# A change to a kernel

A Trainium2 kernel in Tile. Each change is traced through the code before it is run; then its result is given, and at the end why.

## The inputs

From the reference program:

~~~python
D_MODEL = 1024
BATCH = 1
SEQ = 512
DEPTH = 1
RET_HEADS = 8
RET_DK = 128
RET_DV = 256
RET_CHUNK = 128
ROPE_BASE = 10000.0
CONV_CH = D_MODEL
CONV_WIDTH = 31
D_FF = 2816
LN_EPS = 1e-5
QK_W = RET_HEADS * RET_DK
V_W = RET_HEADS * RET_DV
SPLIT_POINTS = tuple(int(p) for p in np.cumsum([QK_W, QK_W, V_W, V_W, CONV_CH, CONV_CH, D_MODEL]))
IN_W = 2 * QK_W + 2 * V_W + 2 * CONV_CH + 2 * D_MODEL
kernel_name = "hybrid_retention_conformer_macaron_deepnorm"
_first_inputs = setup_inputs
_narrow_inputs = setup_inputs
~~~

The reference program's inputs, by name, type and shape:

~~~text
x: float32 [1, 512, 1024]
ffn1_w_gate: float32 [1, 1024, 2816]
ffn1_w_up: float32 [1, 1024, 2816]
ffn1_w_down: float32 [1, 2816, 1024]
ln1_g: float32 [1, 1024]
ln1_b: float32 [1, 1024]
w_in: float32 [1, 1024, 10240]
b_in: float32 [1, 10240]
ret_gn_g: float32 [1, 2048]
conv_k: float32 [1, 31, 1, 1024]
conv_b: float32 [1, 1024]
conv_ln_g: float32 [1, 1024]
conv_ln_b: float32 [1, 1024]
w_ret_o: float32 [1, 2048, 1024]
w_conv_o: float32 [1, 1024, 1024]
w_out: float32 [1, 1024, 1024]
ln2_g: float32 [1, 1024]
ln2_b: float32 [1, 1024]
ffn2_w_gate: float32 [1, 1024, 2816]
ffn2_w_up: float32 [1, 1024, 2816]
ffn2_w_down: float32 [1, 2816, 1024]
ln3_g: float32 [1, 1024]
ln3_b: float32 [1, 1024]
~~~

## The kernel

This version passes the check below.

~~~python
from contextlib import ExitStack
import concourse.bass as bass
import concourse.tile as tile
from concourse import mybir
from concourse.masks import make_identity
from concourse._compat import with_exitstack
F32 = mybir.dt.float32
F32R = mybir.dt.float32r
AF = mybir.ActivationFunctionType
ALU = mybir.AluOpType
PSUM = bass.MemoryType.PSUM
DRAM = bass.MemoryType.DRAM
P = 128
S = 512
D = 1024
FF = 2816
H = 8
KD = D // P
ST = S // P
NF = FF // P
TAPS = 31
PAD = TAPS - 1
EPS = 1e-5
ALPHA = 2.0 ** 0.25
KR = 4
C_BIN = 0
C_CK = C_BIN + 80
C_CB = C_CK + 8 * TAPS
C_CG = C_CB + 8
C_CLB = C_CG + 8
C_GN = C_CLB + 8
NV = C_GN + 16
T_Q, T_K, T_V, T_G, T_A, T_B, T_R, T_C = 0, 8, 16, 32, 48, 56, 64, 72
@with_exitstack
def block_kernel(ctx, tc, ap, out):
    nc = tc.nc
    const = ctx.enter_context(tc.tile_pool(name="const", bufs=1))
    wpool = ctx.enter_context(tc.tile_pool(name="wpool", bufs=4))
    xpool = ctx.enter_context(tc.tile_pool(name="xpool", bufs=1))
    psum = ctx.enter_context(tc.tile_pool(name="psum", bufs=4, space=PSUM))
    dram = ctx.enter_context(tc.tile_pool(name="dram", bufs=1, space=DRAM))
    def pair():
        return psum.tile([P, 1024], F32, name="ps", tag="ps")
    def split(hi, lo, src):
        nc.scalar.copy(hi, src)
        nc.vector.tensor_tensor(lo, src, hi.bitcast(F32), op=ALU.subtract)
    def load_unit(src):
        raw = wpool.tile([P, 2048], F32, name="raw", tag="raw", bufs=2)
        nc.sync.dma_start(raw, src)
        parts = []
        for i in range(2):
            hi = wpool.tile([P, 1024], F32R, name="whi", tag="whi")
            lo = wpool.tile([P, 1024], F32R, name="wlo", tag="wlo")
            split(hi, lo, raw[:, i * 1024:(i + 1) * 1024])
            parts.append((hi, lo))
        return parts
    def mm3(ps, w, x, wsl, xsl, first, last):
        (wh, wl), (xh, xl) = w, x
        nc.tensor.matmul(ps, wh[wsl], xh[xsl], start=first, stop=False)
        nc.tensor.matmul(ps, wh[wsl], xl[xsl], start=False, stop=False)
        nc.tensor.matmul(ps, wl[wsl], xh[xsl], start=False, stop=last)
    xh = xpool.tile([P, KD, S], F32R, name="xh")
    xl = xpool.tile([P, KD, S], F32R, name="xl")
    vec = const.tile([P, NV], F32, name="vec")
    ident = const.tile([P, P], F32, name="ident")
    make_identity(nc, ident)
    mhalf = const.tile([P, ST], F32, name="mhalf")
    nc.gpsimd.memset(mhalf, -0.5)
    scratch1 = dram.tile([ST, P, D], F32, name="scratch1")
    scratch2 = dram.tile([ST, P, D], F32, name="scratch2")
    def vcol(i):
        return vec[:, i:i + 1]
    def feat_proj(ps, w, col):
        for k in range(KD):
            sl = (slice(None), slice(col + k * P, col + (k + 1) * P))
            mm3(ps, w, (xh, xl), sl, (slice(None), k, slice(None)), k == 0, k == KD - 1)
    def layer_norm(lnp, acc, res, res_scale, eps, row, dst, transposed):
        gb = lnp.tile([P, D], F32, name="ln_g", tag="ln_g")
        bb = lnp.tile([P, D], F32, name="ln_b", tag="ln_b")
        nc.sync.dma_start(gb, ap["ln"][row:row + 1, :].partition_broadcast(P))
        nc.sync.dma_start(bb, ap["ln"][row + 1:row + 2, :].partition_broadcast(P))
        for st in range(ST):
            r = lnp.tile([P, D], F32, name="ln_r", tag="ln_r", bufs=2)
            nc.sync.dma_start(r, res[st])
            y = lnp.tile([P, D], F32, name="ln_y", tag="ln_y", bufs=2)
            tot = lnp.tile([P, 1], F32, name="ln_s", tag="ln_s", bufs=4)
            nc.vector.scalar_tensor_tensor(y, r, res_scale, acc[st], op0=ALU.mult, op1=ALU.add, accum_out=tot)
            nmu = lnp.tile([P, 1], F32, name="ln_m", tag="ln_m", bufs=4)
            nc.vector.tensor_scalar_mul(nmu, tot, -1.0 / D)
            ssq = lnp.tile([P, 1], F32, name="ln_q", tag="ln_q", bufs=4)
            nc.scalar.activation(r, y, AF.Square, bias=nmu, accum_out=ssq)
            var = lnp.tile([P, 1], F32, name="ln_v", tag="ln_v", bufs=4)
            nc.vector.tensor_scalar(var, ssq, 1.0 / D, eps, op0=ALU.mult, op1=ALU.add)
            rstd = lnp.tile([P, 1], F32, name="ln_i", tag="ln_i", bufs=4)
            nc.gpsimd.tensor_tensor(rstd, var, mhalf[:, 0:1], op=ALU.pow)
            nc.vector.scalar_tensor_tensor(y, y, nmu, gb, op0=ALU.add, op1=ALU.mult)
            nc.vector.scalar_tensor_tensor(y, y, rstd, bb, op0=ALU.mult, op1=ALU.add)
            nc.sync.dma_start(dst[st], y)
            if transposed:
                tp = pair()
                for k in range(KD):
                    nc.tensor.transpose(tp[:, k * P:(k + 1) * P], y[:, k * P:(k + 1) * P], ident)
                tp3 = tp.rearrange("p (k s) -> p k s", s=P)
                sl = slice(st * P, (st + 1) * P)
                split(xh[:, :, sl], xl[:, :, sl], tp3)
    def token_proj(nk, parts_of, w_of):
        acc = [pair() for _ in range(ST)]
        def step(k, st, a, w):
            (ah, al), (wh, wl) = a, w
            sl = slice(st * P, (st + 1) * P)
            for x, ws in ((ah, (wh, wl)), (al, (wh,))):
                for wi, wx in enumerate(ws):
                    for hf in range(2):
                        nc.tensor.matmul(
                            acc[st][:, hf * 512:(hf + 1) * 512], x[:, sl], wx[:, hf * 512:(hf + 1) * 512],
                            start=(k == 0 and x is ah and wi == 0),
                            stop=(k == nk - 1 and x is al),
                        )
        for k in range(nk - KR):
            a, w = parts_of(k), w_of(k)
            for st in range(ST):
                step(k, st, a, w)
        tail = [(k, parts_of(k), w_of(k)) for k in range(nk - KR, nk)]
        for st in range(ST):
            for k, a, w in tail:
                step(k, st, a, w)
        return acc
    def unit_rows(dr):
        cache = {}
        def get(k):
            if k // 2 not in cache:
                cache[k // 2] = load_unit(dr[k // 2])
            return cache[k // 2][k % 2]
        return get
    def ffn(w_gu, w_dn, res, row, dst, transposed):
        with tc.tile_pool(name="ffn", bufs=2) as fp:
            h = [fp.tile([P, S], F32, name=f"h{ft}", tag="h", bufs=NF) for ft in range(NF)]
            for ft in range(NF):
                g_w, u_w = load_unit(w_gu[ft])
                ps = pair()
                feat_proj(ps[:, :S], g_w, 0)
                feat_proj(ps[:, S:], u_w, 0)
                sg = fp.tile([P, S], F32, name="sg")
                nc.scalar.activation(sg, ps[:, :S], AF.Silu)
                nc.vector.tensor_tensor(h[ft], ps[:, S:], sg, op=ALU.mult)
            def parts_of(k):
                hh = fp.tile([P, S], F32R, name="hh", bufs=KR + 1)
                hl = fp.tile([P, S], F32R, name="hl", bufs=KR + 1)
                split(hh, hl, h[k])
                return hh, hl
            acc = token_proj(NF, parts_of, unit_rows(w_dn))
            layer_norm(fp, acc, res, 2.0 * ALPHA, 4.0 * EPS, row, dst, transposed)
    with tc.tile_pool(name="xin", bufs=KD) as xp:
        for k in range(KD):
            xr = xp.tile([P, S], F32, name="xr")
            nc.sync.dma_start(xr, ap["xT"][:, k, :])
            split(xh[:, k, :], xl[:, k, :], xr)
    nc.sync.dma_start(vec, ap["vec"])
    ffn(ap["w1gu"], ap["w1dn"], ap["x"], 0, scratch1, True)
    w_in = ap["w_in"]
    with ExitStack() as mix:
        mp = mix.enter_context(tc.tile_pool(name="mix", bufs=1))
        cv = mp.tile([P, KD, S], F32, name="cv")
        def tok():
            return mp.tile([P, S], F32, name="z", tag="z", bufs=16)
        z = []
        with ExitStack() as hd:
            hp_ = hd.enter_context(tc.tile_pool(name="heads", bufs=1))
            cs = hp_.tile([P, 2, S], F32, name="cs")
            nc.sync.dma_start(cs, ap["cs"])
            conv_todo = []
            def conv_gen(i, up):
                c = cv[:, i, :]
                nc.vector.tensor_scalar(c, up[:, 0:S], vcol(C_CK + i * TAPS), vcol(C_CB + i), op0=ALU.mult, op1=ALU.add)
                for t in range(1, TAPS):
                    yield
                    nc.vector.scalar_tensor_tensor(c, up[:, t:t + S], vcol(C_CK + i * TAPS + t), c, op0=ALU.mult, op1=ALU.add)
            def conv_some(n):
                while n > 0 and conv_todo:
                    try:
                        next(conv_todo[0])
                    except StopIteration:
                        conv_todo.pop(0)
                    n -= 1
            for i in range(KD):
                b_w, a_w = load_unit(w_in[i])
                ps = pair()
                feat_proj(ps[:, :S], b_w, 0)
                feat_proj(ps[:, S:], a_w, 0)
                sgb = hp_.tile([P, S], F32, name="sgb", tag="t1", bufs=2)
                nc.scalar.activation(sgb, ps[:, :S], AF.Sigmoid, bias=vcol(C_BIN + T_B + i))
                up = hp_.tile([P, PAD + S], F32, name="up", bufs=3)
                nc.gpsimd.memset(up[:, :PAD], 0.0)
                nc.vector.scalar_tensor_tensor(up[:, PAD:], ps[:, S:], vcol(C_BIN + T_A + i), sgb, op0=ALU.add, op1=ALU.mult)
                conv_todo.append(conv_gen(i, up))
                conv_some(10)
            for hp in range(H // 2):
                base = 8 + 6 * hp
                qk = []
                for which, t0 in enumerate((T_Q, T_K)):
                    ws = load_unit(w_in[base + which])
                    ps = pair()
                    for j in range(2):
                        feat_proj(ps[:, j * S:(j + 1) * S], ws[j], 0)
                    for j in range(2):
                        pj = ps[:, j * S:(j + 1) * S]
                        bcol = C_BIN + t0 + 2 * hp + j
                        rc = hp_.tile([P, S], F32, name="rc", tag="t1", bufs=2)
                        rs = hp_.tile([P, S], F32, name="rs", tag="t2", bufs=2)
                        nc.scalar.activation(rs[0:64], pj[64:128], AF.Identity, bias=vec[64:128, bcol:bcol + 1])
                        nc.scalar.activation(rs[64:128], pj[0:64], AF.Identity, bias=vec[0:64, bcol:bcol + 1])
                        nc.vector.scalar_tensor_tensor(rc, pj, vcol(bcol), cs[:, 0, :], op0=ALU.add, op1=ALU.mult)
                        nc.vector.tensor_tensor(rs, rs, cs[:, 1, :], op=ALU.mult)
                        nc.vector.tensor_tensor(rc, rc, rs, op=ALU.add)
                        rh = hp_.tile([P, S], F32R, name="rh", tag="rh", bufs=4)
                        rl = hp_.tile([P, S], F32R, name="rl", tag="rl", bufs=4)
                        split(rh, rl, rc)
                        qk.append((rh, rl))
                    conv_some(10)
                bv = hp_.tile([P, 512], F32, name="bv", bufs=1)
                nc.sync.dma_start(bv, ap["b_v"][hp:hp + 1, :].partition_broadcast(P))
                vps = [pair(), pair()]
                for kk in range(2):
                    ws = load_unit(w_in[base + 2 + kk])
                    for k4 in range(4):
                        k = kk * 4 + k4
                        wh, wl = ws[k4 // 2]
                        csl = slice((k4 % 2) * 512, (k4 % 2) * 512 + 512)
                        for st in range(ST):
                            o = vps[st // 2][:, (st % 2) * 512:(st % 2) * 512 + 512]
                            ssl = slice(st * P, (st + 1) * P)
                            nc.tensor.matmul(o, xh[:, k, ssl], wh[:, csl], start=(k == 0), stop=False)
                            nc.tensor.matmul(o, xh[:, k, ssl], wl[:, csl], start=False, stop=False)
                            nc.tensor.matmul(o, xl[:, k, ssl], wh[:, csl], start=False, stop=(k == KD - 1))
                    conv_some(10)
                v = []
                for st in range(ST):
                    o = vps[st // 2][:, (st % 2) * 512:(st % 2) * 512 + 512]
                    vf = hp_.tile([P, 512], F32, name="vf", tag="t1", bufs=2)
                    nc.vector.tensor_tensor(vf, o, bv, op=ALU.add)
                    vh = hp_.tile([P, 512], F32R, name="vh", tag="vh", bufs=4)
                    vl = hp_.tile([P, 512], F32R, name="vl", tag="vl", bufs=4)
                    split(vh, vl, vf)
                    v.append((vh, vl))
                sg = []
                for kk in range(2):
                    ws = load_unit(w_in[base + 4 + kk])
                    ps = pair()
                    for j in range(2):
                        feat_proj(ps[:, j * S:(j + 1) * S], ws[j], 0)
                    for j in range(2):
                        g = hp_.tile([P, S], F32, name="g", tag="g", bufs=4)
                        nc.scalar.activation(g, ps[:, j * S:(j + 1) * S], AF.Silu, bias=vcol(C_BIN + T_G + 4 * hp + 2 * kk + j))
                        sg.append(g)
                    conv_some(10)
                for j in range(2):
                    hh = 2 * hp + j
                    q, k_ = qk[j], qk[2 + j]
                    mask = hp_.tile([P, S], F32, name="mask", bufs=1)
                    nc.sync.dma_start(mask, ap["mask"][hh])
                    ph = hp_.tile([P, 1280], F32R, name="ph")
                    pl = hp_.tile([P, 1280], F32R, name="pl")
                    off, offs = 0, []
                    for jj in range(2):
                        ps = pair()
                        for jb in (2 * jj, 2 * jj + 1):
                            n = S - jb * P
                            o = ps[:, (jb % 2) * 512:(jb % 2) * 512 + n]
                            mm3(o, k_, q, (slice(None), slice(jb * P, (jb + 1) * P)), (slice(None), slice(jb * P, S)), True, True)
                            pf = hp_.tile([P, S], F32, name="pf", tag="t2", bufs=2)
                            nc.vector.tensor_tensor(pf[:, :n], o, mask[:, :n], op=ALU.mult)
                            split(ph[:, off:off + n], pl[:, off:off + n], pf[:, :n])
                            offs.append(off)
                            off += n
                    rp = pair()
                    stats = hp_.tile([P, ST, 6], F32, name="gst", bufs=2)
                    mv = hp_.tile([P, ST, 2], F32, name="gmv", bufs=2)
                    for ib in range(ST):
                        o = rp[:, ib * 256:(ib + 1) * 256]
                        for jb in range(ib + 1):
                            psl = (slice(None), slice(offs[jb] + (ib - jb) * P, offs[jb] + (ib - jb + 1) * P))
                            mm3(o, (ph, pl), v[jb], psl, (slice(None), slice(j * 256, (j + 1) * 256)), jb == 0, jb == ib)
                        nc.vector.bn_stats(stats[:, ib, :], o)
                        nc.vector.bn_aggr(mv[:, ib, :], stats[:, ib, :])
                    rstd = hp_.tile([P, ST], F32, name="grs", bufs=2)
                    nmr = hp_.tile([P, ST], F32, name="gnm", bufs=2)
                    nc.vector.tensor_scalar_add(rstd, mv[:, :, 1], EPS)
                    nc.gpsimd.tensor_tensor(rstd, rstd, mhalf, op=ALU.pow)
                    nc.vector.scalar_tensor_tensor(nmr, mv[:, :, 0], -1.0, rstd, op0=ALU.mult, op1=ALU.mult)
                    rn = hp_.tile([P, ST, 256], F32, name="rn", bufs=1)
                    for ib in range(ST):
                        nc.scalar.activation(rn[:, ib, :], rp[:, ib * 256:(ib + 1) * 256], AF.Identity,
                                             bias=nmr[:, ib:ib + 1], scale=rstd[:, ib:ib + 1])
                    tp = pair()
                    for e in range(2):
                        for ib in range(ST):
                            nc.tensor.transpose(tp[:, e * 512 + ib * P:e * 512 + (ib + 1) * P], rn[:, ib, e * P:(e + 1) * P], ident)
                    for e in range(2):
                        i = 2 * hh + e
                        z.append(tok())
                        nc.vector.scalar_tensor_tensor(z[i], tp[:, e * 512:(e + 1) * 512], vcol(C_GN + i), sg[2 * j + e], op0=ALU.mult, op1=ALU.mult)
                    conv_some(10)
            conv_some(10 ** 6)
        lp = mix.enter_context(tc.tile_pool(name="late", bufs=1))
        acc = [pair() for _ in range(4)]
        w_of = unit_rows(ap["w_ret"])
        for k in range(16):
            zh = lp.tile([P, S], F32R, name="zh", bufs=2)
            zl = lp.tile([P, S], F32R, name="zl", bufs=2)
            split(zh, zl, z[k])
            w = w_of(k)
            for dt in range(KD):
                mm3(acc[dt // 2][:, (dt % 2) * 512:(dt % 2) * 512 + 512], w, (zh, zl),
                    (slice(None), slice(dt * P, (dt + 1) * P)), (slice(None), slice(None)), k == 0, k == 15)
        rt = [tok() for _ in range(KD)]
        for i in range(KD):
            nc.scalar.copy(rt[i], acc[i // 2][:, (i % 2) * S:(i % 2) * S + S])
        stats = lp.tile([P, ST, 2, 6], F32, name="cst")
        mv = lp.tile([P, ST, 2], F32, name="cmv")
        for st in range(ST):
            tp = pair()
            for i in range(KD):
                nc.tensor.transpose(tp[:, i * P:(i + 1) * P], cv[:, i, st * P:(st + 1) * P], ident)
            for hf in range(2):
                nc.vector.bn_stats(stats[:, st, hf, :], tp[:, hf * 512:(hf + 1) * 512])
            nc.vector.bn_aggr(mv[:, st, :], stats[:, st, :, :])
        rstd = lp.tile([P, ST], F32, name="crs")
        nc.vector.tensor_scalar_add(rstd, mv[:, :, 1], EPS)
        nc.gpsimd.tensor_tensor(rstd, rstd, mhalf, op=ALU.pow)
        bc = lp.tile([P, 2, ST, P], F32, name="cbc", tag="ln_y", bufs=2)
        nc.vector.tensor_copy(bc[:, 0], mv[:, :, 0:1].to_broadcast([P, ST, P]))
        nc.vector.tensor_copy(bc[:, 1], rstd.unsqueeze(2).to_broadcast([P, ST, P]))
        mr = pair()
        for a in range(2):
            for st in range(ST):
                nc.tensor.transpose(mr[:, a * 512 + st * P:a * 512 + (st + 1) * P], bc[:, a, st, :], ident)
        ch = lp.tile([P, KD, S], F32R, name="ch")
        cl = lp.tile([P, KD, S], F32R, name="cl")
        for i in range(KD):
            c = cv[:, i, :]
            nc.vector.tensor_tensor(c, c, mr[:, :512], op=ALU.subtract)
            nc.vector.tensor_tensor(c, c, mr[:, 512:], op=ALU.mult)
            nc.scalar.activation(c, c, AF.Silu, bias=vcol(C_CLB + i), scale=vcol(C_CG + i))
            split(ch[:, i, :], cl[:, i, :], c)
        sc = [tok() for _ in range(KD)]
        for i in range(KD):
            ws = load_unit(w_in[32 + i])
            ps = pair()
            feat_proj(ps[:, :S], ws[0], 0)
            feat_proj(ps[:, S:], ws[1], 0)
            sr = lp.tile([P, S], F32, name="sr", bufs=2)
            nc.scalar.activation(sr, ps[:, :S], AF.Sigmoid, bias=vcol(C_BIN + T_R + i))
            nc.scalar.activation(sc[i], ps[:, S:], AF.Sigmoid, bias=vcol(C_BIN + T_C + i))
            nc.vector.tensor_tensor(rt[i], rt[i], sr, op=ALU.mult)
        m = []
        for u in range(4):
            ws = load_unit(ap["w_conv"][u])
            ps = pair()
            for j in range(2):
                i = 2 * u + j
                o = ps[:, j * S:(j + 1) * S]
                for k in range(KD):
                    mm3(o, ws[j], (ch, cl), (slice(None), slice(k * P, (k + 1) * P)), (slice(None), k, slice(None)), k == 0, k == KD - 1)
                mf = lp.tile([P, S], F32, name="mf", tag="sr", bufs=2)
                nc.vector.tensor_tensor(mf, o, sc[i], op=ALU.mult)
                nc.vector.tensor_tensor(mf, mf, rt[i], op=ALU.add)
                m.append((xh[:, i, :], xl[:, i, :]))
                split(*m[i], mf)
        acc = token_proj(KD, lambda k: m[k], unit_rows(ap["w_out"]))
        layer_norm(lp, acc, scratch1, ALPHA, EPS, 2, scratch2, True)
    ffn(ap["w2gu"], ap["w2dn"], scratch2, 4, out, False)
_OUT_SHAPE = (1, S, D)
def _constants(np):
    f = np.float32
    half = P // 2
    freqs = (f(10000.0) ** (-(np.arange(half, dtype=f) / f(half)))).astype(f)
    ang = (np.arange(S, dtype=f)[:, None] * freqs[None, :]).astype(f)
    cos = np.cos(ang.astype(np.float64)).astype(f).T
    sin = np.sin(ang.astype(np.float64)).astype(f).T
    cs = np.stack([np.concatenate([cos, cos]), np.concatenate([-sin, sin])], axis=1)
    log_g = np.log(f(1.0) - np.exp2(f(-5.0) - np.arange(H, dtype=f)).astype(f)).astype(np.float64)
    diff = np.arange(S)[None, :] - np.arange(P)[:, None]
    mask = np.where(diff[None] >= 0, np.exp(np.maximum(diff, 0)[None] * log_g[:, None, None]), 0.0) * P ** -0.5
    return np.ascontiguousarray(cs, f), np.ascontiguousarray(mask, f)
def _layout(np, i):
    def feat(w, n):
        kt = w.shape[0] // P
        return w.reshape(kt, P, n, P).transpose(2, 1, 0, 3).reshape(n, P, kt * P)
    def rows(w):
        return w.reshape(-1, 2, P, D).transpose(0, 2, 1, 3).reshape(-1, P, 2 * D)
    def two(a, b):
        return np.concatenate([a, b], axis=2)
    o = {}
    x = i["x"][0]
    o["x"] = x.reshape(ST, P, D)
    o["xT"] = x.T.reshape(KD, P, S).transpose(1, 0, 2)
    for n in ("1", "2"):
        o[f"w{n}gu"] = two(feat(i[f"ffn{n}_w_gate"][0], NF), feat(i[f"ffn{n}_w_up"][0], NF))
        o[f"w{n}dn"] = rows(i[f"ffn{n}_w_down"][0])
    w = i["w_in"][0]
    t = feat(w, 80)
    units = [two(t[T_B:T_B + 8], t[T_A:T_A + 8])]
    wv = w[:, T_V * P:T_G * P].reshape(2, 4, P, 4, 512)
    for hp in range(H // 2):
        for t0 in (T_Q + 2 * hp, T_K + 2 * hp):
            units.append(two(t[t0:t0 + 1], t[t0 + 1:t0 + 2]))
        units.append(wv[:, :, :, hp, :].transpose(0, 2, 1, 3).reshape(2, P, 2048))
        for t0 in (T_G + 4 * hp, T_G + 4 * hp + 2):
            units.append(two(t[t0:t0 + 1], t[t0 + 1:t0 + 2]))
    units.append(two(t[T_R:T_R + 8], t[T_C:T_C + 8]))
    o["w_in"] = np.concatenate(units)
    o["w_ret"] = rows(i["w_ret_o"][0])
    c = feat(i["w_conv_o"][0], 8)
    o["w_conv"] = two(c[0::2], c[1::2])
    o["w_out"] = rows(i["w_out"][0])
    b = i["b_in"][0]
    o["b_v"] = b[T_V * P:T_G * P].reshape(4, 512)
    ck = i["conv_k"][0][:, 0, :].T.reshape(8, P, TAPS).transpose(1, 0, 2).reshape(P, 8 * TAPS)
    o["vec"] = np.concatenate(
        [b.reshape(80, P).T, ck]
        + [i[n][0].reshape(-1, P).T for n in ("conv_b", "conv_ln_g", "conv_ln_b", "ret_gn_g")], axis=1)
    o["ln"] = np.stack([i[f"ln{n}_{c}"][0] for n in (1, 2, 3) for c in "gb"])
    return o
def kernel(**inputs):
    import numpy as np
    import concourse.bacc as bacc
    from concourse.bass_utils import run_bass_kernel_spmd
    arrays = _layout(np, {k: np.asarray(v) for k, v in inputs.items()})
    arrays["cs"], arrays["mask"] = _constants(np)
    nc = bacc.Bacc("TRN2", target_bir_lowering=False, num_devices=1)
    feeds, aps = {}, {}
    for name, a in arrays.items():
        a = np.ascontiguousarray(a)
        feeds[f"in_{name}_dram"] = a
        aps[name] = nc.dram_tensor(f"in_{name}_dram", a.shape, mybir.dt.from_np(a.dtype), kind="ExternalInput").ap()
    out = nc.dram_tensor("out_dram", (ST, P, D), F32, kind="ExternalOutput").ap()
    with tile.TileContext(nc) as tc:
        block_kernel(tc, aps, out)
    r = run_bass_kernel_spmd(nc, [feeds], core_ids=[0])
    return r.results[0]["out_dram"].reshape(_OUT_SHAPE)
~~~

## The check

Each version is built for the chip and then run in the instruction-level simulator with its race detector on. The run must end, and the outputs must be finite and agree with the reference within bounds. A version can fail by a data race, a semaphore race, a deadlock, NaN or inf, wrong values, a read of memory that it has not written, or a refusal by the build. The simulator fills memory that was never written with NaN and refuses most reads of bytes that still belong to an earlier tile. Tile gives a tile its slot at its first write; tiles of one tag take their slots in the order in which the code first writes them, while other ready work may be reordered; a deadlock over slots is found when the kernel is built.

## Change 1, to the kernel above

~~~diff
--- before.py
+++ after.py
@@ -23,6 +23,10 @@
 EPS = 1e-5
 ALPHA = 2.0 ** 0.25
 KR = 4
+CONV_N = 6
+WHOLE = (slice(0, S),)
+AFTER_LN = (slice(0, 2 * P), slice(2 * P, 3 * P), slice(3 * P, S))
+U_QK, U_V, U_G, U_L, U_R = 0, 8, 16, 24, 32
 C_BIN = 0
 C_CK = C_BIN + 80
 C_CB = C_CK + 8 * TAPS
@@ -70,10 +74,10 @@
     scratch2 = dram.tile([ST, P, D], F32, name="scratch2")
     def vcol(i):
         return vec[:, i:i + 1]
-    def feat_proj(ps, w, col):
+    def feat_proj(ps, w, c=slice(0, S)):
         for k in range(KD):
-            sl = (slice(None), slice(col + k * P, col + (k + 1) * P))
-            mm3(ps, w, (xh, xl), sl, (slice(None), k, slice(None)), k == 0, k == KD - 1)
+            sl = (slice(None), slice(k * P, (k + 1) * P))
+            mm3(ps[:, c], w, (xh, xl), sl, (slice(None), k, c), k == 0, k == KD - 1)
     def layer_norm(lnp, acc, res, res_scale, eps, row, dst, transposed):
         gb = lnp.tile([P, D], F32, name="ln_g", tag="ln_g")
         bb = lnp.tile([P, D], F32, name="ln_b", tag="ln_b")
@@ -132,14 +136,15 @@
                 cache[k // 2] = load_unit(dr[k // 2])
             return cache[k // 2][k % 2]
         return get
-    def ffn(w_gu, w_dn, res, row, dst, transposed):
+    def ffn(w_gu, w_dn, res, row, dst, transposed, first):
         with tc.tile_pool(name="ffn", bufs=2) as fp:
             h = [fp.tile([P, S], F32, name=f"h{ft}", tag="h", bufs=NF) for ft in range(NF)]
             for ft in range(NF):
                 g_w, u_w = load_unit(w_gu[ft])
                 ps = pair()
-                feat_proj(ps[:, :S], g_w, 0)
-                feat_proj(ps[:, S:], u_w, 0)
+                for c in first if ft == 0 else WHOLE:
+                    feat_proj(ps[:, :S], g_w, c)
+                    feat_proj(ps[:, S:], u_w, c)
                 sg = fp.tile([P, S], F32, name="sg")
                 nc.scalar.activation(sg, ps[:, :S], AF.Silu)
                 nc.vector.tensor_tensor(h[ft], ps[:, S:], sg, op=ALU.mult)
@@ -156,83 +161,88 @@
             nc.sync.dma_start(xr, ap["xT"][:, k, :])
             split(xh[:, k, :], xl[:, k, :], xr)
     nc.sync.dma_start(vec, ap["vec"])
-    ffn(ap["w1gu"], ap["w1dn"], ap["x"], 0, scratch1, True)
+    ffn(ap["w1gu"], ap["w1dn"], ap["x"], 0, scratch1, True, WHOLE)
     w_in = ap["w_in"]
     with ExitStack() as mix:
         mp = mix.enter_context(tc.tile_pool(name="mix", bufs=1))
         cv = mp.tile([P, KD, S], F32, name="cv")
         def tok():
             return mp.tile([P, S], F32, name="z", tag="z", bufs=16)
+        conv_todo = []
+        def conv_gen(i, up):
+            c = cv[:, i, :]
+            nc.vector.tensor_scalar(c, up[:, 0:S], vcol(C_CK + i * TAPS), vcol(C_CB + i), op0=ALU.mult, op1=ALU.add)
+            for t in range(1, TAPS):
+                yield
+                nc.vector.scalar_tensor_tensor(c, up[:, t:t + S], vcol(C_CK + i * TAPS + t), c, op0=ALU.mult, op1=ALU.add)
+        def conv_some(n):
+            while n > 0 and conv_todo:
+                try:
+                    next(conv_todo[0])
+                except StopIteration:
+                    conv_todo.pop(0)
+                n -= 1
+        def gate_unit(i, pool, sc):
+            ws = load_unit(w_in[U_R + i])
+            ps = pair()
+            feat_proj(ps[:, :S], ws[0])
+            feat_proj(ps[:, S:], ws[1])
+            sr = pool.tile([P, S], F32, name="sr", tag="sr", bufs=2)
+            nc.scalar.activation(sr, ps[:, :S], AF.Sigmoid, bias=vcol(C_BIN + T_R + i))
+            nc.scalar.activation(sc, ps[:, S:], AF.Sigmoid, bias=vcol(C_BIN + T_C + i))
+            return sr
         z = []
-        with ExitStack() as hd:
-            hp_ = hd.enter_context(tc.tile_pool(name="heads", bufs=1))
+        with tc.tile_pool(name="heads", bufs=1) as hp_:
             cs = hp_.tile([P, 2, S], F32, name="cs")
             nc.sync.dma_start(cs, ap["cs"])
-            conv_todo = []
-            def conv_gen(i, up):
-                c = cv[:, i, :]
-                nc.vector.tensor_scalar(c, up[:, 0:S], vcol(C_CK + i * TAPS), vcol(C_CB + i), op0=ALU.mult, op1=ALU.add)
-                for t in range(1, TAPS):
-                    yield
-                    nc.vector.scalar_tensor_tensor(c, up[:, t:t + S], vcol(C_CK + i * TAPS + t), c, op0=ALU.mult, op1=ALU.add)
-            def conv_some(n):
-                while n > 0 and conv_todo:
-                    try:
-                        next(conv_todo[0])
-                    except StopIteration:
-                        conv_todo.pop(0)
-                    n -= 1
-            for i in range(KD):
-                b_w, a_w = load_unit(w_in[i])
+            def glu(i):
+                ws = load_unit(w_in[U_L + i])
                 ps = pair()
-                feat_proj(ps[:, :S], b_w, 0)
-                feat_proj(ps[:, S:], a_w, 0)
+                feat_proj(ps[:, :S], ws[0])
+                feat_proj(ps[:, S:], ws[1])
                 sgb = hp_.tile([P, S], F32, name="sgb", tag="t1", bufs=2)
                 nc.scalar.activation(sgb, ps[:, :S], AF.Sigmoid, bias=vcol(C_BIN + T_B + i))
-                up = hp_.tile([P, PAD + S], F32, name="up", bufs=3)
+                up = mp.tile([P, PAD + S], F32, name="up", bufs=3)
                 nc.gpsimd.memset(up[:, :PAD], 0.0)
                 nc.vector.scalar_tensor_tensor(up[:, PAD:], ps[:, S:], vcol(C_BIN + T_A + i), sgb, op0=ALU.add, op1=ALU.mult)
                 conv_todo.append(conv_gen(i, up))
-                conv_some(10)
-            for hp in range(H // 2):
-                base = 8 + 6 * hp
-                qk = []
-                for which, t0 in enumerate((T_Q, T_K)):
-                    ws = load_unit(w_in[base + which])
-                    ps = pair()
-                    for j in range(2):
-                        feat_proj(ps[:, j * S:(j + 1) * S], ws[j], 0)
-                    for j in range(2):
-                        pj = ps[:, j * S:(j + 1) * S]
-                        bcol = C_BIN + t0 + 2 * hp + j
-                        rc = hp_.tile([P, S], F32, name="rc", tag="t1", bufs=2)
-                        rs = hp_.tile([P, S], F32, name="rs", tag="t2", bufs=2)
-                        nc.scalar.activation(rs[0:64], pj[64:128], AF.Identity, bias=vec[64:128, bcol:bcol + 1])
-                        nc.scalar.activation(rs[64:128], pj[0:64], AF.Identity, bias=vec[0:64, bcol:bcol + 1])
-                        nc.vector.scalar_tensor_tensor(rc, pj, vcol(bcol), cs[:, 0, :], op0=ALU.add, op1=ALU.mult)
-                        nc.vector.tensor_tensor(rs, rs, cs[:, 1, :], op=ALU.mult)
-                        nc.vector.tensor_tensor(rc, rc, rs, op=ALU.add)
-                        rh = hp_.tile([P, S], F32R, name="rh", tag="rh", bufs=4)
-                        rl = hp_.tile([P, S], F32R, name="rl", tag="rl", bufs=4)
-                        split(rh, rl, rc)
-                        qk.append((rh, rl))
-                    conv_some(10)
-                bv = hp_.tile([P, 512], F32, name="bv", bufs=1)
+            def qk_proj(h, cols=WHOLE):
+                ws = load_unit(w_in[U_QK + h])
+                ps = pair()
+                for c in cols:
+                    feat_proj(ps[:, :S], ws[0], c)
+                    feat_proj(ps[:, S:], ws[1], c)
+                r = []
+                for j, t0 in enumerate((T_Q, T_K)):
+                    pj = ps[:, j * S:(j + 1) * S]
+                    bcol = C_BIN + t0 + h
+                    rc = hp_.tile([P, S], F32, name="rc", tag="t1", bufs=2)
+                    rs = hp_.tile([P, S], F32, name="rs", tag="t2", bufs=2)
+                    nc.scalar.activation(rs[0:64], pj[64:128], AF.Identity, bias=vec[64:128, bcol:bcol + 1])
+                    nc.scalar.activation(rs[64:128], pj[0:64], AF.Identity, bias=vec[0:64, bcol:bcol + 1])
+                    nc.vector.scalar_tensor_tensor(rc, pj, vcol(bcol), cs[:, 0, :], op0=ALU.add, op1=ALU.mult)
+                    nc.vector.tensor_tensor(rs, rs, cs[:, 1, :], op=ALU.mult)
+                    nc.vector.tensor_tensor(rc, rc, rs, op=ALU.add)
+                    rh = hp_.tile([P, S], F32R, name="rh", tag="rh", bufs=2)
+                    rl = hp_.tile([P, S], F32R, name="rl", tag="rl", bufs=2)
+                    split(rh, rl, rc)
+                    r.append((rh, rl))
+                return r
+            def v_half(hp, kk, vps):
+                ws = load_unit(w_in[U_V + 2 * hp + kk])
+                for k4 in range(4):
+                    k = kk * 4 + k4
+                    wh, wl = ws[k4 // 2]
+                    csl = slice((k4 % 2) * 512, (k4 % 2) * 512 + 512)
+                    for st in range(ST):
+                        o = vps[st // 2][:, (st % 2) * 512:(st % 2) * 512 + 512]
+                        ssl = slice(st * P, (st + 1) * P)
+                        nc.tensor.matmul(o, xh[:, k, ssl], wh[:, csl], start=(k == 0), stop=False)
+                        nc.tensor.matmul(o, xh[:, k, ssl], wl[:, csl], start=False, stop=False)
+                        nc.tensor.matmul(o, xl[:, k, ssl], wh[:, csl], start=False, stop=(k == KD - 1))
+            def v_out(hp, vps):
+                bv = hp_.tile([P, 512], F32, name="bv")
                 nc.sync.dma_start(bv, ap["b_v"][hp:hp + 1, :].partition_broadcast(P))
-                vps = [pair(), pair()]
-                for kk in range(2):
-                    ws = load_unit(w_in[base + 2 + kk])
-                    for k4 in range(4):
-                        k = kk * 4 + k4
-                        wh, wl = ws[k4 // 2]
-                        csl = slice((k4 % 2) * 512, (k4 % 2) * 512 + 512)
-                        for st in range(ST):
-                            o = vps[st // 2][:, (st % 2) * 512:(st % 2) * 512 + 512]
-                            ssl = slice(st * P, (st + 1) * P)
-                            nc.tensor.matmul(o, xh[:, k, ssl], wh[:, csl], start=(k == 0), stop=False)
-                            nc.tensor.matmul(o, xh[:, k, ssl], wl[:, csl], start=False, stop=False)
-                            nc.tensor.matmul(o, xl[:, k, ssl], wh[:, csl], start=False, stop=(k == KD - 1))
-                    conv_some(10)
                 v = []
                 for st in range(ST):
                     o = vps[st // 2][:, (st % 2) * 512:(st % 2) * 512 + 512]
@@ -242,79 +252,125 @@
                     vl = hp_.tile([P, 512], F32R, name="vl", tag="vl", bufs=4)
                     split(vh, vl, vf)
                     v.append((vh, vl))
-                sg = []
-                for kk in range(2):
-                    ws = load_unit(w_in[base + 4 + kk])
+                return v
+            def g_unit(h):
+                ws = load_unit(w_in[U_G + h])
+                ps = pair()
+                gs = []
+                for j in range(2):
+                    feat_proj(ps[:, j * S:(j + 1) * S], ws[j])
+                for j in range(2):
+                    g = hp_.tile([P, S], F32, name="g", tag="g", bufs=2)
+                    nc.scalar.activation(g, ps[:, j * S:(j + 1) * S], AF.Silu, bias=vcol(C_BIN + T_G + 2 * h + j))
+                    gs.append(g)
+                return gs
+            def scores(h, qk):
+                q, k_ = qk
+                mask = hp_.tile([P, S], F32, name="mask")
+                nc.sync.dma_start(mask, ap["mask"][h])
+                ph = hp_.tile([P, 1280], F32R, name="ph")
+                pl = hp_.tile([P, 1280], F32R, name="pl")
+                off, offs = 0, []
+                for jj in range(2):
                     ps = pair()
-                    for j in range(2):
-                        feat_proj(ps[:, j * S:(j + 1) * S], ws[j], 0)
-                    for j in range(2):
-                        g = hp_.tile([P, S], F32, name="g", tag="g", bufs=4)
-                        nc.scalar.activation(g, ps[:, j * S:(j + 1) * S], AF.Silu, bias=vcol(C_BIN + T_G + 4 * hp + 2 * kk + j))
-                        sg.append(g)
-                    conv_some(10)
-                for j in range(2):
-                    hh = 2 * hp + j
-                    q, k_ = qk[j], qk[2 + j]
-                    mask = hp_.tile([P, S], F32, name="mask", bufs=1)
-                    nc.sync.dma_start(mask, ap["mask"][hh])
-                    ph = hp_.tile([P, 1280], F32R, name="ph")
-                    pl = hp_.tile([P, 1280], F32R, name="pl")
-                    off, offs = 0, []
-                    for jj in range(2):
-                        ps = pair()
-                        for jb in (2 * jj, 2 * jj + 1):
-                            n = S - jb * P
-                            o = ps[:, (jb % 2) * 512:(jb % 2) * 512 + n]
-                            mm3(o, k_, q, (slice(None), slice(jb * P, (jb + 1) * P)), (slice(None), slice(jb * P, S)), True, True)
-                            pf = hp_.tile([P, S], F32, name="pf", tag="t2", bufs=2)
-                            nc.vector.tensor_tensor(pf[:, :n], o, mask[:, :n], op=ALU.mult)
-                            split(ph[:, off:off + n], pl[:, off:off + n], pf[:, :n])
-                            offs.append(off)
-                            off += n
-                    rp = pair()
-                    stats = hp_.tile([P, ST, 6], F32, name="gst", bufs=2)
-                    mv = hp_.tile([P, ST, 2], F32, name="gmv", bufs=2)
+                    for jb in (2 * jj, 2 * jj + 1):
+                        n = S - jb * P
+                        o = ps[:, (jb % 2) * 512:(jb % 2) * 512 + n]
+                        mm3(o, k_, q, (slice(None), slice(jb * P, (jb + 1) * P)), (slice(None), slice(jb * P, S)), True, True)
+                        pf = hp_.tile([P, S], F32, name="pf", tag="t2", bufs=2)
+                        nc.vector.tensor_tensor(pf[:, :n], o, mask[:, :n], op=ALU.mult)
+                        split(ph[:, off:off + n], pl[:, off:off + n], pf[:, :n])
+                        offs.append(off)
+                        off += n
+                return ph, pl, offs
+            def retain(h, p, v):
+                ph, pl, offs = p
+                j = h % 2
+                rp = pair()
+                stats = hp_.tile([P, ST, 6], F32, name="gst", bufs=2)
+                mv = hp_.tile([P, ST, 2], F32, name="gmv", bufs=2)
+                for ib in range(ST):
+                    o = rp[:, ib * 256:(ib + 1) * 256]
+                    for jb in range(ib + 1):
+                        psl = (slice(None), slice(offs[jb] + (ib - jb) * P, offs[jb] + (ib - jb + 1) * P))
+                        mm3(o, (ph, pl), v[jb], psl, (slice(None), slice(j * 256, (j + 1) * 256)), jb == 0, jb == ib)
+                    nc.vector.bn_stats(stats[:, ib, :], o)
+                    nc.vector.bn_aggr(mv[:, ib, :], stats[:, ib, :])
+                rstd = hp_.tile([P, ST], F32, name="grs", bufs=2)
+                nmr = hp_.tile([P, ST], F32, name="gnm", bufs=2)
+                nc.vector.tensor_scalar_add(rstd, mv[:, :, 1], EPS)
+                nc.gpsimd.tensor_tensor(rstd, rstd, mhalf, op=ALU.pow)
+                nc.vector.scalar_tensor_tensor(nmr, mv[:, :, 0], -1.0, rstd, op0=ALU.mult, op1=ALU.mult)
+                rn = hp_.tile([P, ST, 256], F32, name="rn")
+                for ib in range(ST):
+                    nc.scalar.activation(rn[:, ib, :], rp[:, ib * 256:(ib + 1) * 256], AF.Identity,
+                                         bias=nmr[:, ib:ib + 1], scale=rstd[:, ib:ib + 1])
+                return rn
+            def gated(h, rn, gs):
+                tp = pair()
+                for e in range(2):
                     for ib in range(ST):
-                        o = rp[:, ib * 256:(ib + 1) * 256]
-                        for jb in range(ib + 1):
-                            psl = (slice(None), slice(offs[jb] + (ib - jb) * P, offs[jb] + (ib - jb + 1) * P))
-                            mm3(o, (ph, pl), v[jb], psl, (slice(None), slice(j * 256, (j + 1) * 256)), jb == 0, jb == ib)
-                        nc.vector.bn_stats(stats[:, ib, :], o)
-                        nc.vector.bn_aggr(mv[:, ib, :], stats[:, ib, :])
-                    rstd = hp_.tile([P, ST], F32, name="grs", bufs=2)
-                    nmr = hp_.tile([P, ST], F32, name="gnm", bufs=2)
-                    nc.vector.tensor_scalar_add(rstd, mv[:, :, 1], EPS)
-                    nc.gpsimd.tensor_tensor(rstd, rstd, mhalf, op=ALU.pow)
-                    nc.vector.scalar_tensor_tensor(nmr, mv[:, :, 0], -1.0, rstd, op0=ALU.mult, op1=ALU.mult)
-                    rn = hp_.tile([P, ST, 256], F32, name="rn", bufs=1)
-                    for ib in range(ST):
-                        nc.scalar.activation(rn[:, ib, :], rp[:, ib * 256:(ib + 1) * 256], AF.Identity,
-                                             bias=nmr[:, ib:ib + 1], scale=rstd[:, ib:ib + 1])
-                    tp = pair()
-                    for e in range(2):
-                        for ib in range(ST):
-                            nc.tensor.transpose(tp[:, e * 512 + ib * P:e * 512 + (ib + 1) * P], rn[:, ib, e * P:(e + 1) * P], ident)
-                    for e in range(2):
-                        i = 2 * hh + e
-                        z.append(tok())
-                        nc.vector.scalar_tensor_tensor(z[i], tp[:, e * 512:(e + 1) * 512], vcol(C_GN + i), sg[2 * j + e], op0=ALU.mult, op1=ALU.mult)
-                    conv_some(10)
-            conv_some(10 ** 6)
+                        nc.tensor.transpose(tp[:, e * 512 + ib * P:e * 512 + (ib + 1) * P], rn[:, ib, e * P:(e + 1) * P], ident)
+                for e in range(2):
+                    i = 2 * h + e
+                    z.append(tok())
+                    nc.vector.scalar_tensor_tensor(z[i], tp[:, e * 512:(e + 1) * 512], vcol(C_GN + i), gs[e], op0=ALU.mult, op1=ALU.mult)
+            glus = iter(range(KD))
+            qk = qk_proj(0, AFTER_LN)
+            glu(next(glus))
+            for hp in range(H // 2):
+                a, b = 2 * hp, 2 * hp + 1
+                vps = [pair(), pair()]
+                v_half(hp, 0, vps)
+                conv_some(CONV_N)
+                pa = scores(a, qk)
+                v_half(hp, 1, vps)
+                v = v_out(hp, vps)
+                conv_some(CONV_N)
+                qk = qk_proj(b)
+                conv_some(CONV_N)
+                ra = retain(a, pa, v)
+                ga = g_unit(a)
+                conv_some(CONV_N)
+                gated(a, ra, ga)
+                pb = scores(b, qk)
+                glu(next(glus))
+                conv_some(CONV_N)
+                rb = retain(b, pb, v)
+                gb = g_unit(b)
+                conv_some(CONV_N)
+                gated(b, rb, gb)
+                if hp < H // 2 - 1:
+                    qk = qk_proj(b + 1)
+                    conv_some(CONV_N)
+                    glu(next(glus))
+                    conv_some(CONV_N)
+        gp = mix.enter_context(tc.tile_pool(name="gates", bufs=1))
+        sc = [gp.tile([P, S], F32, name=f"sc{i}") for i in range(KD)]
+        rt = [gp.tile([P, S], F32, name=f"rt{i}") for i in range(KD)]
+        sr0 = gate_unit(0, gp, sc[0])
+        with tc.tile_pool(name="ret", bufs=1) as rp_:
+            zp = []
+            for k in range(16):
+                zh = rp_.tile([P, S], F32R, name=f"zh{k}")
+                zl = rp_.tile([P, S], F32R, name="zl", tag="zl", bufs=16)
+                split(zh, zl, z[k])
+                zp.append((zh, zl))
+            for i in range(KD):
+                ws = load_unit(ap["w_ret"][i])
+                ps = pair()
+                for k in range(16):
+                    sl = (slice(None), slice((k % 8) * P, (k % 8 + 1) * P))
+                    mm3(ps[:, :S], ws[k // 8], zp[k], sl, (slice(None), slice(None)), k == 0, k == 15)
+                conv_some(CONV_N)
+                nc.scalar.copy(rt[i], ps[:, :S])
+        nc.vector.tensor_tensor(rt[0], rt[0], sr0, op=ALU.mult)
         lp = mix.enter_context(tc.tile_pool(name="late", bufs=1))
-        acc = [pair() for _ in range(4)]
-        w_of = unit_rows(ap["w_ret"])
-        for k in range(16):
-            zh = lp.tile([P, S], F32R, name="zh", bufs=2)
-            zl = lp.tile([P, S], F32R, name="zl", bufs=2)
-            split(zh, zl, z[k])
-            w = w_of(k)
-            for dt in range(KD):
-                mm3(acc[dt // 2][:, (dt % 2) * 512:(dt % 2) * 512 + 512], w, (zh, zl),
-                    (slice(None), slice(dt * P, (dt + 1) * P)), (slice(None), slice(None)), k == 0, k == 15)
-        rt = [tok() for _ in range(KD)]
-        for i in range(KD):
-            nc.scalar.copy(rt[i], acc[i // 2][:, (i % 2) * S:(i % 2) * S + S])
+        for i in range(1, 3):
+            sr = gate_unit(i, gp, sc[i])
+            nc.vector.tensor_tensor(rt[i], rt[i], sr, op=ALU.mult)
+            conv_some(2 * CONV_N)
+        conv_some(10 ** 6)
         stats = lp.tile([P, ST, 2, 6], F32, name="cst")
         mv = lp.tile([P, ST, 2], F32, name="cmv")
         for st in range(ST):
@@ -330,27 +386,24 @@
         bc = lp.tile([P, 2, ST, P], F32, name="cbc", tag="ln_y", bufs=2)
         nc.vector.tensor_copy(bc[:, 0], mv[:, :, 0:1].to_broadcast([P, ST, P]))
         nc.vector.tensor_copy(bc[:, 1], rstd.unsqueeze(2).to_broadcast([P, ST, P]))
+        sr = gate_unit(3, gp, sc[3])
+        nc.vector.tensor_tensor(rt[3], rt[3], sr, op=ALU.mult)
         mr = pair()
         for a in range(2):
             for st in range(ST):
                 nc.tensor.transpose(mr[:, a * 512 + st * P:a * 512 + (st + 1) * P], bc[:, a, st, :], ident)
+        cl = lp.tile([P, KD, S], F32R, name="cl")
         ch = lp.tile([P, KD, S], F32R, name="ch")
-        cl = lp.tile([P, KD, S], F32R, name="cl")
-        for i in range(KD):
+        def conv_ln(i):
             c = cv[:, i, :]
             nc.vector.tensor_tensor(c, c, mr[:, :512], op=ALU.subtract)
             nc.vector.tensor_tensor(c, c, mr[:, 512:], op=ALU.mult)
             nc.scalar.activation(c, c, AF.Silu, bias=vcol(C_CLB + i), scale=vcol(C_CG + i))
             split(ch[:, i, :], cl[:, i, :], c)
-        sc = [tok() for _ in range(KD)]
-        for i in range(KD):
-            ws = load_unit(w_in[32 + i])
-            ps = pair()
-            feat_proj(ps[:, :S], ws[0], 0)
-            feat_proj(ps[:, S:], ws[1], 0)
-            sr = lp.tile([P, S], F32, name="sr", bufs=2)
-            nc.scalar.activation(sr, ps[:, :S], AF.Sigmoid, bias=vcol(C_BIN + T_R + i))
-            nc.scalar.activation(sc[i], ps[:, S:], AF.Sigmoid, bias=vcol(C_BIN + T_C + i))
+        for i in range(4, KD):
+            conv_ln(2 * i - 8)
+            conv_ln(2 * i - 7)
+            sr = gate_unit(i, gp, sc[i])
             nc.vector.tensor_tensor(rt[i], rt[i], sr, op=ALU.mult)
         m = []
         for u in range(4):
@@ -361,14 +414,14 @@
                 o = ps[:, j * S:(j + 1) * S]
                 for k in range(KD):
                     mm3(o, ws[j], (ch, cl), (slice(None), slice(k * P, (k + 1) * P)), (slice(None), k, slice(None)), k == 0, k == KD - 1)
-                mf = lp.tile([P, S], F32, name="mf", tag="sr", bufs=2)
+                mf = lp.tile([P, S], F32, name="mf", bufs=2)
                 nc.vector.tensor_tensor(mf, o, sc[i], op=ALU.mult)
                 nc.vector.tensor_tensor(mf, mf, rt[i], op=ALU.add)
                 m.append((xh[:, i, :], xl[:, i, :]))
                 split(*m[i], mf)
         acc = token_proj(KD, lambda k: m[k], unit_rows(ap["w_out"]))
         layer_norm(lp, acc, scratch1, ALPHA, EPS, 2, scratch2, True)
-    ffn(ap["w2gu"], ap["w2dn"], scratch2, 4, out, False)
+    ffn(ap["w2gu"], ap["w2dn"], scratch2, 4, out, False, AFTER_LN)
 _OUT_SHAPE = (1, S, D)
 def _constants(np):
     f = np.float32
@@ -399,17 +452,16 @@
         o[f"w{n}dn"] = rows(i[f"ffn{n}_w_down"][0])
     w = i["w_in"][0]
     t = feat(w, 80)
-    units = [two(t[T_B:T_B + 8], t[T_A:T_A + 8])]
-    wv = w[:, T_V * P:T_G * P].reshape(2, 4, P, 4, 512)
-    for hp in range(H // 2):
-        for t0 in (T_Q + 2 * hp, T_K + 2 * hp):
-            units.append(two(t[t0:t0 + 1], t[t0 + 1:t0 + 2]))
-        units.append(wv[:, :, :, hp, :].transpose(0, 2, 1, 3).reshape(2, P, 2048))
-        for t0 in (T_G + 4 * hp, T_G + 4 * hp + 2):
-            units.append(two(t[t0:t0 + 1], t[t0 + 1:t0 + 2]))
-    units.append(two(t[T_R:T_R + 8], t[T_C:T_C + 8]))
+    wv = w[:, T_V * P:T_G * P].reshape(2, 4, P, 4, 512).transpose(3, 0, 2, 1, 4).reshape(8, P, 2048)
+    units = [
+        two(t[T_Q:T_Q + 8], t[T_K:T_K + 8]),
+        wv,
+        two(t[T_G:T_A:2], t[T_G + 1:T_A:2]),
+        two(t[T_B:T_B + 8], t[T_A:T_A + 8]),
+        two(t[T_R:T_R + 8], t[T_C:T_C + 8]),
+    ]
     o["w_in"] = np.concatenate(units)
-    o["w_ret"] = rows(i["w_ret_o"][0])
+    o["w_ret"] = feat(i["w_ret_o"][0], 8)
     c = feat(i["w_conv_o"][0], 8)
     o["w_conv"] = two(c[0::2], c[1::2])
     o["w_out"] = rows(i["w_out"][0])
~~~

### Trace

**1. The hunks in order.**
- Constants: `CONV_N`, `WHOLE`, `AFTER_LN`, and unit bases `U_QK` to `U_R`.
- `feat_proj`: a column slice replaces the offset.
- `ffn`: gains `first`, which chunks the columns of unit 0.
- Mixer: `conv_todo` and its generators move out of the heads scope. `gate_unit` is new, and tag `up` moves to pool `mix`.
- Heads: work goes one head at a time. `rh`, `rl` and `g` drop to 2 slots.
- New pool `gates` holds `sc0..7`, `rt0..7` and tag `sr`.
- New pool `ret` holds `zh0..15` and tag `zl` with 16 slots. `w_ret` is consumed per output tile.
- Late: gate units are interleaved, `ch`/`cl` are swapped, and `mf` gets its own tag.
- `_layout`: `w_in` is regrouped, and `w_ret` goes through `feat`.

**2. Chunked projections.** Does a later chunk's `start` damage an earlier one? `AFTER_LN` gives columns 0:256, 256:384 and 384:512 of one 2 KiB bank. Each `feat_proj(ps[:, :S], g_w, c)` runs k = 0..7 to the end before the next chunk begins. The Trainium skill's PSUM page says `first_mm` clears bits over the bank and not data, so finished columns keep their sums. The call on `ps[:, S:]` lies in the other bank. Operands `(slice(None), k, c)` have matching widths of 256, 128 and 128. Harmless.

**3. Host layout.** Unit `U_QK + h` is q tile h with k tile h, and `bcol = C_BIN + t0 + h` agrees. `wv` transposed by (3,0,2,1,4) is [hp, kk, p, k4, 512], reshaped to 8 units, and `U_V + 2 * hp + kk` picks the right one. G unit h is tiles 32+2h and 33+2h, with bias `T_G + 2 * h + j`. The L units start at 24, b first. The R units start at 32. `feat(w_ret_o, 8)` has kt = 16, giving [8, 128, 2048], and `ws[k // 8]` with column `(k % 8) * P` is correct. `wh[sl]` is [128,128] against a moving `zh` of 512 columns. Indices agree.

**4. Convolution and the three `up` slots.** Can glu i wait for a convolution that is emitted later? One generator takes 31 calls: the first is `tensor_scalar`, and the 31st does t = 30 and stops. Per `hp`, `glu(2hp+1)` comes after 24 steps, `glu(2hp+2)` after 42, and the trip ends at 48. Steps emitted before each glu:
- glu 3: 72 (needs 31).
- glu 4: 90 (62).
- glu 5: 120 (93).
- glu 6: 138 (124).
- glu 7: 168 (155).

The list is never empty, since glu 2 arrives at 42 against 62 available. The iterator gives 1 + 3·2 + 1 = 8 values. After the heads 180 steps are done. The `ret` loop adds 48 and two gates add 24, making 252 against 248, then `conv_some(10 ** 6)` drains. `cv` is complete before its transposes.

**5. Other head slots.** `rh`/`rl`: `scores(a, qk)` precedes `qk_proj(b)`, and `scores(b, qk)` precedes `qk_proj(b + 1)`. `ph`/`pl`, one slot: `retain(a, pa, v)` precedes `scores(b, qk)`. `g`: `gated(a, ra, ga)` precedes `gb`. `rn`, one slot: `gated(a)` precedes `retain(b)`. `vh`/`vl`, four slots: the last reader `retain(b, pb, v)` precedes the next `v_out`. No slot cycle there.

**6. PSUM pairs.** Four slots of 4 KiB fill 16 KiB. `vps` keeps two open while `scores(a)` takes two more; the qk and glu pairs before them have their readers earlier in the code. `v_out` ends the `vps` use before `qk_proj(b)`. Late, `mr` holds one slot while the gate pairs cycle through three. No cycle.

**7. SBUF, pools still open at the mixer.** Bytes per partition:
- `const`: `vec` 368·4 = 1472, `ident` 512, `mhalf` padded to 32; total 2016.
- `wpool`: `raw` 2·8192, `whi` 4·4096, `wlo` 4·4096; total 49152.
- `xpool`: 2·16384 = 32768.
- Base: 83936.
- `mix`: `cv` 16384, `z` 16·2048 = 32768, `up` 3·2176 = 6528; total 55680.

Running total: 139616. The skill's SBUF page leaves about 208 KiB = 212992 after the descriptor scratch.

**8. Heads.** `cs` 4096, `t1` 4096, `t2` 4096, `rh` 4096, `rl` 4096, `bv` 2048, `vh` 8192, `vl` 8192, `g` 4096, `mask` 2048, `ph` 5120, `pl` 5120, small tiles 384, `rn` 4096. The sum is 59776, for a total of 199392. This stage has room.

**9. `gates` and `ret`.** `gates` opens after heads closes and stays open: `sc` 8·2048, `rt` 8·2048, `sr` 2·2048, total 36864. The running total is 176480, leaving 36512. Inside it, `zh = rp_.tile([P, S], F32R, name=f"zh{k}")` makes 16 distinct names at 2048 each, 32768, and `zl` with `bufs=16` makes another 32768. `ret` thus asks for 65536, reaching 242016. That is 29024 above 212992, and above the physical 229376 too. The `z` slots cannot lend their bytes: they belong to `mix`, which is still open.

If the tag followed the variable `zh` instead of its name, `ret` would take 34816 and fit at 211296. But all 16 tiles stored in `zp` would then share one slot, while every one is read in the i loop. The second write would wait for readers emitted after it, a cycle. The printed lines do not show the tag rule, though the per-k names only make sense as tags.

**10. Late pool, independent of the tag of `zh`.** `ret` is closed, but `mix` and `gates` remain at 176480. `lp` holds `cst` 192, `cmv` and `crs` 64, `ln_y` 8192, `cl` and `ch` 32768, `mf` 4096, `ln_g` and `ln_b` 8192, `ln_r` 8192, and five small LN tags 640. That is 62336, for a total of 238816, again past 212992 and past 229376. The unchanged version has `cv` and `z` at 49152 over 83936. Its late pool has the same list plus `zh`/`zl` 8192, with `sr` in place of `mf`: 70528. It totals 203616, which fits. What breaks the limit is `rt` and `sc` leaving the recycled `z` slots for 32 KiB of their own, plus `up` and a separate `sr`. So the overflow holds under either reading of the names.

**11. Weighing.** Projections, layout, convolution counts and slot orders all hold. Space does not: two stages exceed the partition by about 28 KiB and 25 KiB, on every schedule, and allocation precedes any run. A slot deadlock is conceivable only under the other tag rule, and even then the late pool overflows. The forecast is a build refusal for lack of SBUF, most likely met at pool `ret`.

Verdict before the run: the build refuses it (chance of passing: 4 in 100).

### Result

The version was refused by the build.

~~~text
ValueError: Not enough space for pool "ret" with 64 kb per partition, max_allocated=0 in MemoryType.SB. There was 35.5 kb per partition left
  Pool allocated at kernel.py:352
  line 490, in kernel: block_kernel(tc, aps, out)
~~~

## Trying a fix

Step 9 found this fault: the message's 64 kb is its 65536 bytes for `zh` and `zl`, and 35.5 kb is close to its remainder of 36512. Step 10 finds the next overflow, in `late`. Both stages need the bytes of the spent `z` slots.

~~~diff
--- before.py
+++ after.py
@@ -167,6 +167,6 @@
         mp = mix.enter_context(tc.tile_pool(name="mix", bufs=1))
         cv = mp.tile([P, KD, S], F32, name="cv")
-        def tok():
-            return mp.tile([P, S], F32, name="z", tag="z", bufs=16)
+        def tok(dt=F32):
+            return mp.tile([P, S], dt, name="z", tag="z", bufs=17)
         conv_todo = []
         def conv_gen(i, up):
@@ -354,5 +354,5 @@
             for k in range(16):
                 zh = rp_.tile([P, S], F32R, name=f"zh{k}")
-                zl = rp_.tile([P, S], F32R, name="zl", tag="zl", bufs=16)
+                zl = tok(F32R)
                 split(zh, zl, z[k])
                 zp.append((zh, zl))
@@ -393,6 +393,6 @@
             for st in range(ST):
                 nc.tensor.transpose(mr[:, a * 512 + st * P:a * 512 + (st + 1) * P], bc[:, a, st, :], ident)
-        cl = lp.tile([P, KD, S], F32R, name="cl")
-        ch = lp.tile([P, KD, S], F32R, name="ch")
+        cl = [tok(F32R) for _ in range(KD)]
+        ch = [tok(F32R) for _ in range(KD)]
         def conv_ln(i):
             c = cv[:, i, :]
@@ -400,5 +400,5 @@
             nc.vector.tensor_tensor(c, c, mr[:, 512:], op=ALU.mult)
             nc.scalar.activation(c, c, AF.Silu, bias=vcol(C_CLB + i), scale=vcol(C_CG + i))
-            split(ch[:, i, :], cl[:, i, :], c)
+            split(ch[i], cl[i], c)
         for i in range(4, KD):
             conv_ln(2 * i - 8)
@@ -414,5 +414,5 @@
                 o = ps[:, j * S:(j + 1) * S]
                 for k in range(KD):
-                    mm3(o, ws[j], (ch, cl), (slice(None), slice(k * P, (k + 1) * P)), (slice(None), k, slice(None)), k == 0, k == KD - 1)
+                    mm3(o, ws[j], (ch[k], cl[k]), (slice(None), slice(k * P, (k + 1) * P)), (slice(None), slice(None)), k == 0, k == KD - 1)
                 mf = lp.tile([P, S], F32, name="mf", bufs=2)
                 nc.vector.tensor_tensor(mf, o, sc[i], op=ALU.mult)
~~~

With 17 slots, `zl0` takes the spare and each later `zl` takes one that an earlier split freed. `ret` needs 32768 of about 34304 bytes. `ch` and `cl` then reuse the slots once the retention matmuls end, so `late` needs 29568. Heads grow to 201440. The risk is a slot cycle or a small uncounted allocation; every freeing reader is emitted earlier, so a pass is likely. Chance of passing: 87 in 100.

The patched version passed the check.

The run confirms the patched version, though not on a chip. Sharing `z` cures the fault: the totals recount to 201440 at heads, 211296 at `ret` and 208096 at `late`. The hunk for `ch` and `cl` was not run alone. The patch gives up the separate `zl` tag, and each `zl` after the first waits for a slot that an earlier split frees.

## Why change 1 failed

A pool must fit in what the open pools leave, with one slot per distinct tag and more where `bufs` asks for them. The rule comes from the message; the SBUF skill page gives the roughly 208 KiB budget. The earlier kernel was protected by `zh` and `zl` at `bufs=2`, and by `rt` and `sc` in recycled `tok()` slots.

On a chip. The build refuses this version, so no program exists and nothing reaches a chip.

The trace in hindsight. Step 9 decided it. Its remainder is 35.66 KiB; the 160 bytes to the message's figure may be rounding or a reserve that the printed code does not show, and they change nothing.

The message settles the doubt left open there, whether tags follow the per-k names: 64 kb needs 16 separate `zh` tiles, so the single-slot cycle of that step does not arise.

Step 9 is right that the `z` slots cannot lend their bytes to pool `ret`, but a tile of tag `z` can take such a slot once its last reader is done. The patched version does exactly this.

Step 10's second overflow recounts to 238816. The failing version never got as far as showing it, and the patched version does not have it. The differences in step 10 add up: 32768 + 6528 + 4096 − 8192 = 35200. Its sentence "So the overflow holds under either reading of the names" does not follow, and step 11 repeats it: were tags taken from the variables, `sc` and `rt` could share one slot each, and `late` would total 210144, under 212992. The message rules that reading out.

To carry over. When a change adds tiles to a pool or moves them to another, add up every pool open at that point, with `bufs` slots per distinct tag (the tile's name where no tag is given), and repeat the sum at each later pool.
